# The last MLP's residual: the trunk's x is transposed one 512-column block per quarter in 64-row halves, and the vector engine adds it straight from PSUM

A Trainium2 kernel in raw Bass, reviewed for correctness before it was run.

## The reference

~~~python
import math
import jax, jax.numpy as jnp
from jax import lax
import numpy as np
D_MODEL = 2048
BATCH = 1
SEQ = 256
DEPTH = 2
CHUNK = 64
EPS = 1e-6
D_MIX = D_MODEL
D_LRU = D_MIX // 2
LRU_BLOCKS = 16
LRU_BLOCK = D_LRU // LRU_BLOCKS
CONV_WIDTH = 4
LRU_C = 8.0
HEAD_DIM = 64
N_Q_HEADS = (D_MIX - D_LRU) // HEAD_DIM
N_KV_HEADS = 2
Q_PER_KV = N_Q_HEADS // N_KV_HEADS
Q_DIM = N_Q_HEADS * HEAD_DIM
KV_DIM = N_KV_HEADS * HEAD_DIM
IN_COLS = 2 * D_LRU + Q_DIM + 2 * KV_DIM
WINDOW = 128
WINDOW_CHUNKS = WINDOW // CHUNK
S5_GROUP = 16
S5_GROUPS = D_MODEL // S5_GROUP
S5_STATE = 64
D_FF = 4 * D_MODEL
N_EVEN = (DEPTH + 1) // 2
N_ODD = DEPTH // 2
NEG_INF = -1e30
kernel_name = "hybrid_rglru_swa_sink_s5_trunk"
def rmsnorm(x, g):
    xf = x.astype(jnp.float32)
    y = xf * lax.rsqrt(jnp.mean(xf * xf, axis=-1, keepdims=True) + EPS) * g.astype(jnp.float32)
    return y.astype(x.dtype)
def _linear_combine(c1, c2):
    a1, b1 = c1
    a2, b2 = c2
    return a1 * a2, a2 * b1 + b2
def causal_depthwise_conv(x, w, b):
    L = x.shape[1]
    xp = jnp.pad(x, ((0, 0), (CONV_WIDTH - 1, 0), (0, 0)))
    y = b + xp[:, 0:L] * w[0]
    for k in range(1, CONV_WIDTH):
        y = y + xp[:, k:k + L] * w[k]
    return y
def rg_lru(x, w_a, b_a, w_x, b_x, lam):
    B_, L, _ = x.shape
    xf = x.astype(jnp.float32)
    xb = xf.reshape(B_, L, LRU_BLOCKS, LRU_BLOCK)
    r = jax.nn.sigmoid(jnp.einsum('blhi,hij->blhj', xb, w_a.astype(jnp.float32)).reshape(B_, L, D_LRU)
                       + b_a.astype(jnp.float32))
    i = jax.nn.sigmoid(jnp.einsum('blhi,hij->blhj', xb, w_x.astype(jnp.float32)).reshape(B_, L, D_LRU)
                       + b_x.astype(jnp.float32))
    log_a = -LRU_C * r * jax.nn.softplus(-lam.astype(jnp.float32))
    a = jnp.exp(log_a)
    u = jnp.sqrt(-jnp.expm1(2.0 * log_a)) * (i * xf)
    _, h = lax.associative_scan(_linear_combine, (a, u), axis=1)
    return h
def swa_sink_attention(q, k, v, q_gain, k_gain, sinks):
    B_, L = q.shape[:2]
    n_chunks = L // CHUNK
    q = rmsnorm(q.astype(jnp.float32), q_gain)
    k = rmsnorm(k.astype(jnp.float32), k_gain)
    v = v.astype(jnp.float32)
    qc = q.reshape(B_, n_chunks, CHUNK, N_KV_HEADS, Q_PER_KV, HEAD_DIM)
    def band(t):
        t = t.reshape(B_, n_chunks, CHUNK, N_KV_HEADS, HEAD_DIM)
        tp = jnp.pad(t, ((0, 0), (WINDOW_CHUNKS - 1, 0), (0, 0), (0, 0), (0, 0)))
        return jnp.concatenate([tp[:, s:s + n_chunks] for s in range(WINDOW_CHUNKS)], axis=2)
    kb, vb = band(k), band(v)
    chunk_idx = jnp.arange(n_chunks)[:, None]
    key_slot = jnp.arange(WINDOW_CHUNKS * CHUNK)[None, :] // CHUNK
    valid = chunk_idx >= (WINDOW_CHUNKS - 1 - key_slot)
    scores = jnp.einsum('bnqkgd,bnjkd->bnkgqj', qc, kb) * (HEAD_DIM ** -0.5)
    scores = jnp.where(valid[None, :, None, None, None, :], scores, NEG_INF)
    sink = sinks.astype(jnp.float32).reshape(N_KV_HEADS, Q_PER_KV)[None, None, :, :, None, None]
    m = jnp.maximum(jnp.max(scores, axis=-1, keepdims=True), sink)
    p = jnp.exp(scores - m)
    denom = jnp.sum(p, axis=-1, keepdims=True) + jnp.exp(sink - m)
    o = jnp.einsum('bnkgqj,bnjkd->bnqkgd', p / denom, vb)
    return o.reshape(B_, L, Q_DIM)
def s5_grouped(u, lam_re, lam_im, log_step, b_re, b_im, c_re, c_im, d_skip):
    B_, L, _ = u.shape
    uf = u.astype(jnp.float32).reshape(B_, L, S5_GROUPS, S5_GROUP)
    lam = lax.complex(lam_re.astype(jnp.float32), lam_im.astype(jnp.float32))
    step = jnp.exp(log_step.astype(jnp.float32))[:, None]
    lam_bar = jnp.exp(lam * step)
    b = lax.complex(b_re.astype(jnp.float32), b_im.astype(jnp.float32))
    b_bar = ((lam_bar - 1.0) / lam)[:, :, None] * b
    bu = jnp.einsum('blgh,gph->blgp', uf.astype(jnp.complex64), b_bar)
    a = jnp.broadcast_to(lam_bar, bu.shape)
    _, h = lax.associative_scan(_linear_combine, (a, bu), axis=1)
    c = lax.complex(c_re.astype(jnp.float32), c_im.astype(jnp.float32))
    y = jnp.real(jnp.einsum('blgp,ghp->blgh', h, c)) \
        + d_skip.astype(jnp.float32).reshape(S5_GROUPS, S5_GROUP) * uf
    return y.reshape(B_, L, D_MODEL)
def setup_inputs(seed: int = 0) -> dict:
    key = jax.random.key(seed)
    ks = jax.random.split(key, 32)
    f32 = jnp.float32
    nrm = lambda k, shape, s: jax.random.normal(k, shape, f32) * s
    x = jax.random.normal(ks[0], (BATCH, SEQ, D_MODEL), f32)
    mix_norm_e = 1.0 + nrm(ks[1], (N_EVEN, D_MODEL), 0.02)
    w_in_e = nrm(ks[2], (N_EVEN, D_MODEL, IN_COLS), D_MODEL ** -0.5)
    conv_w = nrm(ks[3], (N_EVEN, CONV_WIDTH, D_LRU), CONV_WIDTH ** -0.5)
    conv_b = nrm(ks[4], (N_EVEN, D_LRU), 0.01)
    lru_wa = nrm(ks[5], (N_EVEN, LRU_BLOCKS, LRU_BLOCK, LRU_BLOCK), LRU_BLOCK ** -0.5)
    lru_ba = nrm(ks[6], (N_EVEN, D_LRU), 0.01)
    lru_wx = nrm(ks[7], (N_EVEN, LRU_BLOCKS, LRU_BLOCK, LRU_BLOCK), LRU_BLOCK ** -0.5)
    lru_bx = nrm(ks[8], (N_EVEN, D_LRU), 0.01)
    a_pow = jax.random.uniform(ks[9], (N_EVEN, D_LRU), f32, 0.9, 0.999)
    s = a_pow ** (1.0 / LRU_C)
    lru_lambda = jnp.log(s) - jnp.log1p(-s)
    q_gain = 1.0 + nrm(ks[10], (N_EVEN, HEAD_DIM), 0.02)
    k_gain = 1.0 + nrm(ks[11], (N_EVEN, HEAD_DIM), 0.02)
    sinks = nrm(ks[12], (N_EVEN, N_Q_HEADS), 0.5)
    w_out_e = nrm(ks[13], (N_EVEN, D_MIX, D_MODEL), D_MIX ** -0.5)
    mix_norm_o = 1.0 + nrm(ks[14], (N_ODD, D_MODEL), 0.02)
    n_idx = jnp.broadcast_to(jnp.arange(S5_STATE, dtype=f32), (N_ODD, S5_GROUPS, S5_STATE))
    s5_lam_re = -0.5 + nrm(ks[15], (N_ODD, S5_GROUPS, S5_STATE), 0.01)
    s5_lam_im = jnp.pi * n_idx + nrm(ks[16], (N_ODD, S5_GROUPS, S5_STATE), 0.01)
    s5_log_step = jax.random.uniform(ks[17], (N_ODD, S5_GROUPS), f32, math.log(1e-3), math.log(1e-1))
    s5_b_re = nrm(ks[18], (N_ODD, S5_GROUPS, S5_STATE, S5_GROUP), (2 * S5_GROUP) ** -0.5)
    s5_b_im = nrm(ks[19], (N_ODD, S5_GROUPS, S5_STATE, S5_GROUP), (2 * S5_GROUP) ** -0.5)
    s5_c_re = nrm(ks[20], (N_ODD, S5_GROUPS, S5_GROUP, S5_STATE), 0.5)
    s5_c_im = nrm(ks[21], (N_ODD, S5_GROUPS, S5_GROUP, S5_STATE), 0.5)
    s5_d = nrm(ks[22], (N_ODD, D_MODEL), 1.0)
    w_glu = nrm(ks[23], (N_ODD, D_MODEL, 2 * D_MODEL), D_MODEL ** -0.5)
    ffn_norm = 1.0 + nrm(ks[24], (DEPTH, D_MODEL), 0.02)
    w_up = nrm(ks[25], (DEPTH, D_MODEL, D_FF), D_MODEL ** -0.5)
    w_down = nrm(ks[26], (DEPTH, D_FF, D_MODEL), D_FF ** -0.5)
    return {"x": x, "mix_norm_e": mix_norm_e, "w_in_e": w_in_e, "conv_w": conv_w, "conv_b": conv_b,
            "lru_wa": lru_wa, "lru_ba": lru_ba, "lru_wx": lru_wx, "lru_bx": lru_bx,
            "lru_lambda": lru_lambda, "q_gain": q_gain, "k_gain": k_gain, "sinks": sinks,
            "w_out_e": w_out_e, "mix_norm_o": mix_norm_o, "s5_lam_re": s5_lam_re,
            "s5_lam_im": s5_lam_im, "s5_log_step": s5_log_step, "s5_b_re": s5_b_re,
            "s5_b_im": s5_b_im, "s5_c_re": s5_c_re, "s5_c_im": s5_c_im, "s5_d": s5_d,
            "w_glu": w_glu, "ffn_norm": ffn_norm, "w_up": w_up, "w_down": w_down}
def reference(x, mix_norm_e, w_in_e, conv_w, conv_b, lru_wa, lru_ba, lru_wx, lru_bx, lru_lambda,
              q_gain, k_gain, sinks, w_out_e, mix_norm_o, s5_lam_re, s5_lam_im, s5_log_step,
              s5_b_re, s5_b_im, s5_c_re, s5_c_im, s5_d, w_glu, ffn_norm, w_up, w_down):
    B_, L, _ = x.shape
    split_at = [D_LRU, 2 * D_LRU, 2 * D_LRU + Q_DIM, 2 * D_LRU + Q_DIM + KV_DIM]
    for layer in range(DEPTH):
        j = layer // 2
        if layer % 2 == 0:
            h = rmsnorm(x, mix_norm_e[j])
            proj = h @ w_in_e[j]
            x_br, gate_br, q, k, v = jnp.split(proj, split_at, axis=-1)
            x_br = causal_depthwise_conv(x_br, conv_w[j], conv_b[j])
            y_lru = rg_lru(x_br, lru_wa[j], lru_ba[j], lru_wx[j], lru_bx[j], lru_lambda[j]) \
                * jax.nn.gelu(gate_br.astype(jnp.float32))
            y_att = swa_sink_attention(q.reshape(B_, L, N_Q_HEADS, HEAD_DIM),
                                       k.reshape(B_, L, N_KV_HEADS, HEAD_DIM),
                                       v.reshape(B_, L, N_KV_HEADS, HEAD_DIM),
                                       q_gain[j], k_gain[j], sinks[j])
            mixed = jnp.concatenate([y_lru, y_att], axis=-1).astype(x.dtype)
            x = x + mixed @ w_out_e[j]
        else:
            h = rmsnorm(x, mix_norm_o[j])
            y = s5_grouped(h, s5_lam_re[j], s5_lam_im[j], s5_log_step[j], s5_b_re[j], s5_b_im[j],
                           s5_c_re[j], s5_c_im[j], s5_d[j])
            g = jax.nn.gelu(y).astype(x.dtype) @ w_glu[j]
            val, gate = jnp.split(g, 2, axis=-1)
            x = x + val * jax.nn.sigmoid(gate)
        h = rmsnorm(x, ffn_norm[layer])
        x = x + jnp.square(jax.nn.relu(h @ w_up[layer])) @ w_down[layer]
    return x
_drawn_inputs = setup_inputs
def setup_inputs(seed=0):
    import zlib
    import numpy as np
    out = dict(_drawn_inputs(seed))
    spreads = {}
    factors = {'mix_norm_e': 6.058,
     'conv_b': 8.342,
     'lru_ba': 48.781,
     'lru_bx': 46.082,
     'q_gain': 8.0,
     'k_gain': 8.0,
     'sinks': 8.0,
     'mix_norm_o': 184.435,
     's5_lam_re': 200.0,
     'ffn_norm': 8.0}
    for name, (base, spread) in spreads.items():
        noise = np.random.default_rng([zlib.crc32(name.encode()), seed]).standard_normal(out[name].shape)
        drawn = base * np.exp(spread * noise) if base else spread * noise
        out[name] = __import__('jax').numpy.asarray(drawn.astype(out[name].dtype))
    for name, factor in factors.items():
        out[name] = (out[name] * factor).astype(out[name].dtype)
    return out
~~~

## The kernel before

This version passed the check below.

Parts that the change does not touch are left out, as marked.

~~~python
from contextlib import ExitStack, contextmanager
import math
import concourse.bass as bass
from concourse import mybir
F32 = mybir.dt.float32
F32R = mybir.dt.float32r
ACT = mybir.ActivationFunctionType
ALU = mybir.AluOpType
AX = mybir.AxisListType
P = 128
D = 2048
L = 256
KC = D // P
EPS = 1e-6
DL = D // 2
LC = DL // P
NKV = 2
NH = 2 * LC + NKV
HD = 64
CH = 64
NCH = L // CH
QKV0 = 2 * DL
LRU_C = 8.0
FF = 4 * D
QTR = FF // D
UK = 4
NU = KC // UK
TW = 2 * P
NT = 64
TPC = 4
SH = 16
CT = 4
NC4 = L // CT
NSLOT = 6
S_IN, S_OUT, S_DIR, S_COS, S_SIN, S_ALL = 0, 512, 1024, 1280, 1536, 2048
TWO_PI_INV = 1.0 / (2.0 * math.pi)
MAGIC = 1.5 * 2.0 ** 23
PI_HI = 6.28125
PI_MID = 0.0019350051879882812
PI_LO = 2.0 * math.pi - PI_HI - PI_MID
PI_CLAMP = 3.1415925
NP2 = 32 + NH
V_ALONE = 13
INPUTS_AHEAD = 6
P_Q = 0
P_KV = P_Q + 4
P_XB = P_KV + 1
P_GT = P_XB + 4
P_OUT = P_GT + 4
P_MLP0 = P_OUT + 8
P_GLU = P_MLP0 + 16 * QTR
P_MLP1 = P_GLU + 16
SLOT_SUM, SLOT_WIDE, SLOT_Q = 1, 4, 5
# ... lines 54 to 56 left out
N_PCOL = 120
C_BA, C_BX, C_LAM, C_QG, C_KG = 0, 8, 16, 24, 25
N_PCOL2 = 26
N_PAR = 20
# ... lines 61 to 77 left out
@contextmanager
def trips(eng, n, *per_trip):
    entry = [t.value for t, _ in per_trip]
    seen = [t.seen for t, _ in per_trip]
# ... lines 82 to 89 left out
def trunk_kernel(nc, x, mix_norm_e, w_in_e, conv_w, conv_b, lru_wa, lru_ba, lru_wx, lru_bx, lru_lambda,
# ... lines 91 to 94 left out
    with ctx:
        def sb(name, shape, dt=F32, on=ctx):
            return on.enter_context(nc.sbuf_tensor(name, shape, dt))
        def sem(name):
            return ctx.enter_context(nc.semaphore(name))
        par_d = nc.dram_tensor("s5_params", (KC, P, S_ALL), F32, kind="Internal").ap()
        u_d = nc.dram_tensor("s5_u", (KC, P, L), F32, kind="Internal").ap()
        y_d = nc.dram_tensor("s5_y_d", (KC, P, L), F32, kind="Internal").ap()
# ... lines 103 to 186 left out
        ps = ctx.enter_context(nc.psum_tensor("ps", [P, 4, 512], F32))
        px = ctx.enter_context(nc.psum_tensor("px", [P, 4, 512], F32))
# ... lines 189 to 266 left out
        d_loaded = sem("d_loaded")
        ct_mm = sem("ct_mm")
        ct_ready = sem("ct_ready")
        bp_ready = sem("bp_ready")
        cti_ident = sem("cti_ident")
        win_ready = sem("win_ready")
        kd1_ready = sem("kd1_ready")
        k_mm = sem("k_mm")
        kx_ready = sem("kx_ready")
        wout_ready = sem("wout_ready")
        uc_ready = sem("uc_ready")
        pp_zero = sem("pp_zero")
        last_squares = sem("last_squares")
        half_done = sem("half_done")
        half_crossed = sem("half_crossed")
        half_read = sem("half_read")
        half_final = sem("half_final")
        x_turned = sem("x_turned")
        x_moved = sem("x_moved")
        rss_ready = sem("rss_ready")
        us_ready = sem("us_ready")
        s5_v = sem("s5_v")
        s5_rot = sem("s5_rot")
        s5_z = sem("s5_z")
        s5_rho = sem("s5_rho")
        s5_g = sem("s5_g")
        s5_p = sem("s5_p")
        s5_sum = sem("s5_sum")
        s5_y = sem("s5_y")
        s5_ge = sem("s5_ge")
        s5_hi = sem("s5_hi")
        zeroed = sem("zeroed")
        block = ctx.enter_context(nc.Block())
        braw = bc[:, 0].rearrange("p k (j h) -> p k j h", h=SH)
        craw = bc[:, 1].rearrange("p k (c n) -> p k c n", c=KC)
        kshift = bc.rearrange("p w k (c n) -> p (w k) c n", c=KC)
        kdir = stg.rearrange("p b (c n) -> p (b c) n", n=TPC * HD)
        identg = ident.rearrange("p (t g h) -> p g t h", t=TPC, g=2)
        W = [s5w[:, k, :] for k in range(20)]
        step, a, hb, tmp, s2, c2, ac, ea, th = W[:9]
# ... lines 307 to 309 left out
        S = [ls[:, k, :] for k in range(6)]
# ... lines 311 to 340 left out
            return (u // 2, 2 + u % 2) if u < 8 else (u % 4, (u - 8) // 4)
        def out_banks(p):
            b = 2 * ((P_OUT + p) % 2)
            return ps[:, b:b + 2, :] if p < 2 else px[:, 2 * (p - 2):2 * (p - 2) + 2, :]
        def squares_of(j, c):
            return pt[:, j % 2].rearrange("p n q -> p (n q)")[:, c * L:c * L + L]
        def wide_root(half):
            return px[:, half // 2, (half % 2) * L:(half % 2) * L + L]
        def operands_behind(j):
            return ((0, 1), (2, 3), (4, 5, 6), (7,))[j]
        def inputs_beside(c):
            return {0: (6,), 1: (7, 8), 2: (9,), 3: (10, 11), 4: (12,), 5: (13, 14), 6: (15,)}.get(c, ())
        def sum_bank(n):
            return px[:, 0 if n == 3 else 3, 0:L]
        def prepared_at(c):
            return 4 + 41 * c // 15
        def wide(t, s):
            return t[:, s].rearrange("p (k a) n -> p k (a n)", k=2)
        def turned_x(b, h):
            return px[:, 2 * (b % 2) + h, :]
        def block_banks(g0, b):
            return 2 * ((g0 + b) % 2)
        def gain(col):
            return pcol[:, bass.ds(col, 1)]
        def double_pairs(eng, n_pairs, body, *per_pair, first=0, last=0):
            for j in range(first):
                body(j, j % 2)
            mid = (n_pairs - first - last) // 2
            if mid:
                with trips(eng, mid, *per_pair) as i:
                    body(i * 2 + first, 0)
                    body(i * 2 + (first + 1), 1)
            for j in range(n_pairs - last, n_pairs):
                body(j, j % 2)
        @block.sync
        def _(sp):
            def load_pair(g, wide, row0, col0, turn=0):
                for s in range(NU):
                    if not (isinstance(g, int) and g == 0):
                        sp.wait_ge(lo_split, (g - 1) * NU + (s + 1))
                    src = wide[bass.ds(row0 + (s + turn) % NU * UK * P, UK * P), bass.ds(col0, TW)]
                    sp.dma_start(raw[:, s], src.rearrange("(c p) n -> p c n", p=P)).then_inc(landed[s], 16)
            def load_block(g, src, row0, col0):
                for u in range(2 * NU):
                    sp.wait_ge(lo_split, (g - 1) * NU + (u + 1))
                    rows = src[bass.ds(row0 + u * 2 * P, 2 * P), bass.ds(col0, 512)]
                    sp.dma_start(wide(raw, u % NU), rows.rearrange("(c p) n -> p c n", p=P)).then_inc(landed[u % NU], 16)
            def load_mlp(g0, layer, quarters=QTR, blocks=False):
                with sp.Fori(0, quarters) as q:
                    with sp.Fori(0, 8) as j:
# ... lines 391 to 495 left out
            for b in range(3):
                sp.wait_ge(pair_read, g + 2 * (b + 1))
                sp.dma_start(frames[:, :, bass.ts(b, 512)], xin[:, :, bass.ts(b, 512)]).then_inc(out_stored, 16)
            for h in range(2):
                sp.wait_ge(pair_read, g + 7 + h)
                sp.dma_start(frames[:, h, bass.ts(3, 512)], xin[:, h, bass.ts(3, 512)]).then_inc(out_stored, 16)
            sp.wait_ge(out_stored, 16 * 5)
        @block.tensor
        def _(pe):
            mm = nc.tensor.matmul
            pe.wait_ge(consts, 1)
            pe.wait_ge(gain_loaded, 16)
            nc.tensor.transpose(px[:, 3, 0:KC], prow[0:KC, :], ident[0:KC, 0:KC]).then_inc(gain_t, 1)
            def channels_major(i):
                pe.wait_ge(x_loaded[i // 2], 16)
                if i >= 3:
                    pe.wait_ge(x_copied, i - 2)
                    pe.wait_ge(a1_ready, i - 2)
                for c in range(2):
                    for a in range(2):
                        last = nc.tensor.transpose(px[:, i % 3, c * L + a * P:c * L + a * P + P],
                                                   xin[:, a, bass.ts(2 * i + c, P)], ident[:, :])
                last.then_inc(xt_done, 1)
            def first_unit(u):
                s, h = divmod(u, 2)
                pe.wait_ge(lo_split, u + 1)
                pe.wait_ge(a1_ready, 2 * (s + 1))
                for t in range(2):
                    for c in range(UK):
                        k = s * UK + c
                        cols = slice(t * P, t * P + P)
                        mm(ps[:, 2 * h + t, :], Wh[:, u % NU, c, cols], A1[:, k, :], start=(k == 0), stop=False)
                        last = mm(ps[:, 2 * h + t, 0:L], Wl[:, u % NU, c, cols], A1[:, k, 0:L],
                                  start=False, stop=(k == KC - 1))
                last.then_inc(unit_done, 1)
            def token_block(g, d, at, freed, before=None, by_halves=False):
                pe.wait_ge(pair_read, freed)
                def products(u, h):
                    for c in range(2):
                        k = 2 * u + c
                        high = A2[:, k, h * P:h * P + P]
                        low = A2[:, k, L + h * P:L + h * P + P]
                        to = ps[:, d + h, :]
                        mm(to, high, wide(Wh, u % NU)[:, c], start=(k == 0), stop=False)
                        mm(to, high, wide(Wl, u % NU)[:, c], start=False, stop=False)
                        last = mm(to, low, wide(Wh, u % NU)[:, c], start=False, stop=(k == KC - 1))
                    return last
                for u in range(2 * NU):
                    pe.wait_ge(lo_split, g * NU + (u + 1))
                    pe.wait_ge(a2_ready, at + (u + 1))
                    if u == 0 and before:
                        before()
                    last = products(u, 0)
                    if not by_halves or u < NU:
                        products(u, 1).then_inc(unit_done, 1)
                if by_halves:
                    last.then_inc(half_done, 1)
                    for u in range(NU, 2 * NU):
                        products(u, 1).then_inc(unit_done, 1)
            def pair(g, d, A, ready=None, base=0, per_unit=0, turn=0, beside=None, freed=None):
                b = 2 * d
                if freed is not None:
                    pe.wait_ge(pair_read, freed)
                elif not (isinstance(g, int) and g < 2):
                    pe.wait_ge(pair_read, g - 1)
                for s in range(NU):
                    pe.wait_ge(lo_split, g * NU + (s + 1))
                    if ready is not None:
                        pe.wait_ge(ready, base + per_unit * (s + 1))
                    for t in range(2):
                        for c in range(UK):
                            n = s * UK + c
                            k = (n + turn * UK) % KC
                            cols = slice(t * P, t * P + P)
                            mm(ps[:, b + t, :], Wh[:, s, c, cols], A[:, k, :], start=(n == 0), stop=False)
                            last = mm(ps[:, b + t, 0:L], Wl[:, s, c, cols], A[:, k, 0:L], start=False, stop=(n == KC - 1))
# ... lines 572 to 574 left out
            def halved_pair(g, d, A):
                pe.wait_ge(pair_read, g - 1)
                for t, s in ((0, 0), (0, 1), (0, 2), (1, 0), (1, 1), (0, 3), (1, 2), (1, 3)):
                    if t == 0:
# ... lines 579 to 589 left out
            def channel_sum(n):
                pe.wait_ge(squared, 8 * n - (n > 3))
                mm(sum_bank(n), ones[:, :], ss[:, 0], start=True, stop=False)
                mm(sum_bank(n), ones[:, :], ss[:, 1], start=False, stop=True).then_inc(rms_sum, 1)
            def parameters():
                pe.wait_ge(gain_ready, 1)
# ... lines 596 to 716 left out
            for u in range(4 * NU):
                p, s = out_unit(u)
                if u == 0:
                    pe.wait_ge(pair_read, P_OUT - 1)
                if u == 2:
                    pe.wait_ge(pair_read, P_OUT)
                if u == 4:
                    pe.wait_ge(gates_sg, LC)
# ... lines 725 to 764 left out
            def prepare(n):
                if n == prepared_at(0):
                    s5_c_columns(0)
                for c in range(KC):
                    if n == prepared_at(c) + 1:
                        s5_rows_and_kernels(c)
                        if c + 1 < KC:
                            s5_c_columns(c + 1)
            def mlp(g0, a1_at, a1_unit, a2_at, norm, hook):
                def up(j, d, q=0, quarter0=True):
                    pair(q * 16 + j + g0, (g0 + d) % 2, A1, a1_ready, a1_at, a1_unit)
# ... lines 776 to 792 left out
            def s5_in(c):
                pe.wait_ge(us_ready, c + 1)
                pe.wait_ge(rows_loaded[c % NSLOT], 16 * (c // NSLOT + 1))
                if c == 1:
                    pe.wait_ge(pair_read, P_GLU)
                if 2 <= c < V_ALONE:
                    pe.wait_ge(s5_rot, c - 1)
# ... lines 800 to 809 left out
            def s5_out(c):
# ... lines 811 to 824 left out
                last.then_inc(s5_y, 1)
            def position_sum(squares, first, last):
                for j in range(CT):
                    done = mm(sum_bank(3)[:, 0:NC4], comb[:, (CT - j) % CT:(CT - j) % CT + P], squares[:, j::CT],
# ... lines 829 to 835 left out
            pe.wait_ge(last_squares, 2)
            position_sum(cross[:, (P_GLU - 1) % 2, 1], False, True).then_inc(rms_sum, 1)
            pe.wait_ge(rms_var, 3)
            def glu_piece(n):
                u, t = divmod(n, 2)
                s, d = glu_unit(u)
                if n == 0:
                    pe.wait_ge(pair_read, P_GLU)
                if n == 3:
                    pe.wait_ge(s5_rot, V_ALONE - 1)
# ... lines 846 to 848 left out
                for c in range(UK):
                    k = s * UK + c
                    cols = slice(t * P, t * P + P)
                    mm(ps[:, 2 * d + t, :], Wh[:, u % NU, c, cols], A2[:, k, :], start=(k == 0), stop=False)
                    last = mm(ps[:, 2 * d + t, 0:L], Wl[:, u % NU, c, cols], A2[:, k, 0:L],
                              start=False, stop=(k == KC - 1))
                if t == 1:
                    last.then_inc(unit_done, 1)
            s5_in(0)
            s5_in(1)
            for c in range(1, KC):
                if c + 1 < KC:
                    s5_in(c + 1)
                if c >= 2:
                    s5_out(c - 2)
                if c >= 10:
                    glu_piece(c - 10)
            s5_out(KC - 2)
            glu_piece(6)
            s5_out(KC - 1)
            for n in range(7, 4 * NU):
                glu_piece(n)
            for g in range(P_GLU + 2, P_MLP1):
                pair(g, g % 2, A2)
            def token_mlp(g0, a1_at, a1_unit, a2_at, norm):
                def turn_x(b):
                    if b >= 2:
                        pe.wait_ge(x_moved, b - 1)
                    for h in range(2):
                        for c in range(4):
                            last = nc.tensor.transpose(turned_x(b, h)[:, c * P:c * P + P], xT[:, 4 * b + c, h * P:h * P + P],
                                                       ident[:, :])
                    last.then_inc(x_turned, 1)
                for q in range(QTR):
                    for j in range(8):
                        g = q * 16 + j + g0
                        pair(g, g % 2, A1, a1_ready, a1_at, a1_unit, freed=g - 2 if q and j == 0 else None)
                        if q == 0 and j == 0:
                            channel_sum(norm)
                    for b in range(4):
                        g = q * 16 + (g0 + 8 + 2 * b)
                        token_block(g, block_banks(g0, b), q * 8 + a2_at, g - 2 if b else g - 1,
                                    before=(lambda: turn_x(b)) if q == 0 else None, by_halves=q == QTR - 1 and b == 3)
            token_mlp(P_MLP1, 16, 2, 64, 4)
        @block.scalar
        def _(act):
            fn = nc.scalar.activation
            act.dma_start(prow[0:KC, :], mix_norm_e[0].rearrange("(c p) -> c p", p=P)).then_inc(gain_loaded, 16)
            hi = Tally(op_hi)
            xf = Tally(x_final)
            hid = Tally(hid_ready)
            var = Tally(rms_var)
            root = Tally(rms_root)
            gate = Tally(gated)
            act.preload_act_table(ACT.Copy)
            def split(g, s):
                act.wait_ge(landed[s], (g + 1) * 16)
                if not (isinstance(g, int) and g == 0):
                    act.wait_ge(unit_done, (g - 1) * NU + (s + 1))
                fn(Wh[:, s], raw[:, s], ACT.Copy).then_inc(hi_split, 1)
            def cross_terms(d, banks=None):
                banks = ps[:, 2 * d:2 * d + 2, :] if banks is None else banks
                fn(cross[:, d], banks[:, :, L:2 * L], ACT.Copy).then_inc(crossed, 1)
            def pair(g, d, nxt=True, before=None, beside=None, late=0):
                if nxt:
                    for s in range(NU - late):
# ... lines 915 to 934 left out
            for i in range(KC // 2):
                act.wait_ge(xt_done, i + 1)
                src = px[:, i % 3, :].rearrange("p (c t) -> p c t", c=2)
                fn(xT[:, 2 * i:2 * i + 2, :], src, ACT.Copy).then_inc(x_copied, 1)
                for c in range(2):
                    last = fn(A1[:, 2 * i + c, 0:L], src[:, c], ACT.Copy, scale=gain(G_MIX0 + 2 * i + c))
# ... lines 941 to 944 left out
            for a in range(2):
                if a:
                    act.wait_ge(x_squares, a)
                fn(la.rearrange("p c t -> p (c t)"), xin[:, a, :], ACT.Square, accum_out=xsq[:, a:a + 1]).then_inc(x_squares, 1)
            split(2, 0)
            split(2, 1)
# ... lines 951 to 997 left out
            def beside(n):
# ... lines 999 to 1001 left out
                if n == SLOT_Q:
                    act.wait_ge(kd_ready, 1)
                    fn(kd[64:P, 0, :], kvT[0:64, 0, :], ACT.Copy).then_inc(kd_moved, 1)
                    fn(kd[0:64, 1, :], kvT[64:P, 0, :], ACT.Copy).then_inc(kd_moved, 1)
                i, odd = divmod(n - ATT0, 2)
                if odd and 0 <= i < LC:
# ... lines 1008 to 1057 left out
            for j in range(4):
                pair(P_OUT + 4 + j, (P_OUT + j) % 2, before=lambda: act.wait_ge(x_final, j + 3))
                for i in operands_behind(j):
                    operand_from_x(i, G_FF0)
            def half_cross_terms(d, n):
                act.wait_ge(half_done, n)
                fn(cross[:, d, 0], ps[:, 2 * d, L:2 * L], ACT.Copy).then_inc(half_crossed, 1)
            def rest_cross_terms(g, d):
                act.wait_ge(unit_done, (g + 1) * NU)
                fn(cross[:, d, 1], ps[:, 2 * d + 1, L:2 * L], ACT.Copy).then_inc(crossed, 1)
            def mlp(g0, hook, last_hook):
                def up(j, d, q=0, quarter0=True, beside=None):
# ... lines 1070 to 1101 left out
            def s5_b_rows(c):
# ... lines 1103 to 1105 left out
                fn(stg[:, c % 2, S_IN:S_OUT].rearrange("p (b t n) -> p b t n", b=2, t=2),
                   win_bank()[:, :, :, SH:SH + 2 * HD], ACT.Copy).then_inc(win_ready, 1)
            def prepare(n, s):
                for c in range(KC):
# ... lines 1110 to 1142 left out
            def s5_high(c):
                act.wait_ge(y_loaded[c % 4], 16 * (c // 4 + 1))
                fn(A2[:, c, 0:L], yt[:, c % 4, :], ACT.Copy).then_inc(s5_hi, 1)
            var.wait(act)
            root.inc(fn(rss[:, :], nv[:, 0:NC4], ACT.Sqrt))
# ... lines 1148 to 1165 left out
            def glu_gate(j, c):
                act.wait_ge(pair_read, j + (P_GLU + 1))
                gate.inc(fn(cross[:, c], cross[:, c], ACT.Sigmoid))
                xf.wait(act)
# ... lines 1170 to 1179 left out
            split(P_GLU + 2, 1)
            act.wait_ge(unit_done, (P_GLU + 2) * NU - 1)
            cross_terms(P_GLU % 2)
            split(P_GLU + 2, 2)
            act.wait_ge(unit_done, (P_GLU + 2) * NU)
            cross_terms((P_GLU + 1) % 2)
            split(P_GLU + 2, 3)
            glu_gate(1, (P_GLU + 1) % 2)
            with trips(act, 7, (hi, 1), (xf, 1), (gate, 1)) as i:
                glu(i * 2 + 2, 0)
                glu(i * 2 + 3, 1)
            def token_mlp(g0):
                def up(j, d, q=0):
                    pair(q * 16 + j + g0, (g0 + d) % 2,
                         before=rms if isinstance(q, int) and q == 0 and isinstance(j, int) and j == 0 else None)
                    hid.wait(act)
                    c = (g0 + d) % 2
                    hi.inc(fn(A2[:, bass.ds(j * 2, 2), 0:L], cross[:, c], ACT.Copy))
                def move_x(b):
                    act.wait_ge(x_turned, b + 1)
                    fn(xin[:, :, bass.ts(b, 512)], px[:, 2 * (b % 2):2 * (b % 2) + 2, :], ACT.Copy).then_inc(x_moved, 1)
                def downs(q, n=8):
                    for j in range(n):
                        for s in range(NU):
                            split(q * 16 + (g0 + 9 + j), s)
                            if isinstance(q, int) and q == 0 and j % 2 == 0 and s == 1:
                                move_x(j // 2)
                double_pairs(act, 8, up, (hi, 2), (hid, 2), first=2)
                downs(0)
                with trips(act, QTR - 2, (hi, 8), (hid, 8)) as q:
                    double_pairs(act, 8, lambda j, d: up(j, d, q + 1), (hi, 2), (hid, 2))
                    downs(q + 1)
                double_pairs(act, 8, lambda j, d: up(j, d, QTR - 1), (hi, 2), (hid, 2))
                downs(QTR - 1, 7)
            token_mlp(P_MLP1)
        @block.vector
        def _(dve):
            tt, ts, stt = nc.vector.tensor_tensor, nc.vector.tensor_scalar, nc.vector.scalar_tensor_tensor
            seq = Tally(dve_seq)
            hi = Tally(op_hi)
            sums = Tally(rms_sum)
            root = Tally(rms_root)
            gate = Tally(gated)
            def link(ins):
                seq.inc(ins)
                seq.again(dve)
            def split(g, s):
                dve.wait_ge(hi_split, g * NU + (s + 1))
                tt(Wl[:, s], raw[:, s], Wh[:, s].bitcast(F32), ALU.subtract).then_inc(lo_split, 1)
            def parameters():
# ... lines 1230 to 1233 left out
                nc.vector.tensor_copy(lcol[:, :, :], row[:, 146:146 + P].rearrange("p (k j) -> p k j", k=2))
                nc.vector.tensor_copy(scol[:, :], row[:, 274:274 + NT + LC]).then_inc(par_ready, 1)
                dve.wait_ge(par_ready, 1)
                link(nc.vector.tensor_reduce(idm[:, :], ident.rearrange("p (g h j) -> p j h g", g=2, j=CT)[:, CT - 1], AX.X,
# ... lines 1238 to 1240 left out
            dve.wait_ge(gain_t, 1)
            nc.vector.tensor_copy(pcol[:, 0:KC], px[:, 3, 0:KC]).then_inc(gain_ready, 1)
            dve.wait_ge(gain_ready, 1)
            for i in range(KC // 2):
                hi.wait(dve)
                dve.wait_ge(x_copied, i + 1)
                src = px[:, i % 3, :].rearrange("p (c t) -> p c t", c=2)
                for c in range(2):
                    k = 2 * i + c
                    last = stt(A1[:, k, L:2 * L], src[:, c], gain(G_MIX0 + k), A1[:, k, 0:L].bitcast(F32),
                               ALU.mult, ALU.subtract)
                last.then_inc(a1_ready, 1)
                if i % 2 == 1:
                    for u in (i - 1, i):
# ... lines 1255 to 1264 left out
            def rms():
                sums.wait(dve)
                ts(nv[:, :], sum_bank(sums.value), 1.0 / D, EPS, ALU.mult, ALU.add).then_inc(rms_var, 1)
                root.wait(dve)
                inv_root(nv[:, :], rs[:, :], nw[:, :])
            rs2 = rs[:, :].unsqueeze(1).to_broadcast([P, 2, L])
            def pair(g, d, nxt=True, before=None, beside=None, dest=None, late=0, after=None):
                if nxt:
                    for s in range(NU - late):
# ... lines 1274 to 1279 left out
            def evict(g, d, dest=None, banks=None, after=None):
                dve.wait_ge(crossed, g + 1 if after is None else after)
                banks = ps[:, 2 * d:2 * d + 2, :] if banks is None else banks
                tt(cross[:, d] if dest is None else dest, banks[:, :, 0:L], cross[:, d], ALU.add).then_inc(pair_read, 1)
                dve.wait_ge(pair_read, g + 1)
            def projection(g, d, dest, **kw):
                pair(g, d, **kw)
# ... lines 1287 to 1290 left out
            def operand_from_x(j, col):
                hi.wait(dve)
                for c in range(2):
                    k = bass.ds(j + c, 1)
                    last = stt(A1[:, k, L:2 * L], xT[:, k, :], gain(j + (col + c)), A1[:, k, 0:L].bitcast(F32),
                               ALU.mult, ALU.subtract)
                last.then_inc(a1_ready, 1)
            def s5_arguments(part):
                if part == 0:
# ... lines 1300 to 1316 left out
            def s5_inverses(part):
                if part == 0:
                    dve.wait_ge(s5_exp, 2)
                    link(ts(t1, th, -1.0, 1.0, ALU.mult, ALU.add))
                    nc.vector.reciprocal(t1, t1).then_inc(s5_inverse, 1)
                if part == 1:
                    link(tt(n2, lre, lre, ALU.mult))
                    link(tt(W[17], lim, lim, ALU.mult))
                    link(tt(n2, n2, W[17], ALU.add))
                    nc.vector.reciprocal(n2, n2).then_inc(s5_inverse, 1)
                if part == 2:
                    link(ts(S[2], S[1], 2.0, None, ALU.add))
                    nc.vector.reciprocal(S[2], S[2]).then_inc(s5_inverse, 1)
            def head_squares(j):
                if j >= 2:
# ... lines 1332 to 1337 left out
            for half in range(2):
                ts(sq[:, half, 0:P], ident[:, :], xsq[:, half:half + 1], None, ALU.mult).then_inc(squared, 4)
            split(2, 0)
            split(2, 1)
# ... lines 1342 to 1372 left out
            def attended(i):
                hi.wait(dve)
                tt(A2[:, LC + i, L:2 * L], px[:, 3, 0:L], A2[:, LC + i, 0:L].bitcast(F32), ALU.subtract)\
                    .then_inc(a2_ready, 1)
            def normed(i, half):
                return stt(qT[:, i], qT[:, i], pcol2[:, C_QG:C_QG + 1], wide_root(half), ALU.mult, ALU.mult)
            def beside(n):
# ... lines 1380 to 1390 left out
                if n == SLOT_WIDE:
# ... lines 1392 to 1394 left out
                    nc.vector.tensor_copy(kd[0:64, 0, :], kvT[0:64, 0, :])
                    nc.vector.tensor_copy(kd[64:P, 1, :], kvT[64:P, 0, :]).then_inc(kd_ready, 1)
                    normed(0, 0)
                    normed(1, 1).then_inc(q_normed, 1)
# ... lines 1399 to 1446 left out
            def lru_low(h):
                for c in range(4 * h, 4 * h + 4):
                    hi.wait(dve)
                    tt(A2[:, c, L:2 * L], gT[:, c], A2[:, c, 0:L].bitcast(F32), ALU.subtract).then_inc(a2_ready, 1)
            last_gate()
# ... lines 1452 to 1481 left out
            def up(g0, j, d, q=0, quarter0=True, beside=None, after=None):
# ... lines 1483 to 1486 left out
                stt(cross[:, c], cross[:, c], 0.0, cross[:, c], ALU.max, ALU.mult).then_inc(hid_ready, 1)
                hi.wait(dve)
                k = bass.ds(j * 2, 2)
                tt(A2[:, k, L:2 * L], cross[:, c], A2[:, k, 0:L].bitcast(F32), ALU.subtract).then_inc(a2_ready, 1)
            def mlp(g0, hook):
# ... lines 1492 to 1495 left out
                def halved_down(j, d):
# ... lines 1497 to 1500 left out
                    for h in range(2):
                        xs = xT[:, 2 * j + h, :]
                        dve.wait_ge(crossed if h else half_crossed, g + 1 if h else 1)
                        tt(cross[:, c, h], ps[:, 2 * c + h, 0:L], cross[:, c, h], ALU.add).then_inc(pair_read if h else half_read, 1)
                        dve.wait_ge(pair_read if h else half_read, g + 1 if h else 1)
                        tt(xs, xs, cross[:, c, h], ALU.add).then_inc(x_final if h else half_final, 1)
                        dve.wait_ge(x_final if h else half_final, 8 * QTR + 8 if h else 1)
                        tt(cross[:, c, h], xs, xs, ALU.mult).then_inc(last_squares, 1)
                for q in range(QTR - 1):
                    for j in range(8):
                        up(g0, j, j % 2, q, q == 0, beside=lambda s: hook(q * 16 + j, s))
                    for j in range(8):
                        down(j, j % 2, q, beside=lambda s: hook(q * 16 + 8 + j, s))
                double_pairs(dve, 8, lambda j, d: up(g0, j, d, QTR - 1, False), (hi, 2), (seq, 2))
                double_pairs(dve, 8, lambda j, d: halved_down(j, d) if isinstance(j, int) and j == 7 else down(j, d, QTR - 1),
                             last=2)
            def token_mlp(g0):
                def token_up(j, d, q=0):
                    up(g0, j, d, q, isinstance(q, int) and q == 0, after=q * 8 + j + (g0 + 1))
                def block_read(b, h, q):
                    to = xin[:, h, bass.ts(b, 512)]
                    tt(to, ps[:, block_banks(g0, b) + h, :], to, ALU.add).then_inc(pair_read, 1)
                def downs(q):
                    for b in range(4):
                        g = q * 16 + (g0 + 8 + 2 * b)
                        last = isinstance(q, int) and q == QTR - 1 and b == 3
                        for u in range(NU if last else 2 * NU):
                            split(g + 1 + u // NU, u % NU)
                        if last:
                            dve.wait_ge(half_done, 2)
                            block_read(b, 0, q)
                        dve.wait_ge(unit_done, (g + 2) * NU)
                        if isinstance(q, int) and q == 0:
                            dve.wait_ge(x_moved, b + 1)
                        for h in range(1 if last else 0, 2):
                            block_read(b, h, q)
                double_pairs(dve, 8, token_up, (hi, 2), (seq, 2), first=2)
                downs(0)
                with trips(dve, QTR - 2, (hi, 8), (seq, 8)) as q:
                    double_pairs(dve, 8, lambda j, d: token_up(j, d, q + 1), (hi, 2), (seq, 2))
                    downs(q + 1)
                double_pairs(dve, 8, lambda j, d: token_up(j, d, QTR - 1), (hi, 2), (seq, 2))
                downs(QTR - 1)
            def prepare(n, s):
                for c in range(KC):
                    if n == prepared_at(c) + 2 and s == 2:
                        dve.wait_ge(win_ready, c + 1)
                        dve.wait_ge(kd1_ready, c + 1)
                        to = kx[:, c].rearrange("p (b t h) -> p b t h", b=2, t=2)
                        diagonal = kd1[:, c % 2].rearrange("p (b t) h -> p b t h", b=2)
                        link(tt(to, win_bank()[:, :, :, 0:SH], diagonal, ALU.add))
                        tt(to, win_bank()[:, :, :, SH + 2 * HD:2 * SH + 2 * HD], to, ALU.add).then_inc(kx_ready, 1)
            mlp(P_MLP0, prepare)
            sums.wait(dve)
            ts(nv[:, 0:NC4], sum_bank(3)[:, 0:NC4], 1.0 / D, EPS, ALU.mult, ALU.add).then_inc(rms_var, 1)
            root.wait(dve)
            inv_root(nv[:, 0:NC4], rss[:, :], nw[:, 0:NC4], done=rss_ready)
            split(P_GLU, 2)
            split(P_GLU, 3)
            def s5_rotate(c):
                dve.wait_ge(s5_v, c + 1)
# ... lines 1562 to 1609 left out
        def _(pool):
# ... lines 1611 to 1625 left out
            pool.wait_ge(consts, 1)
            def rows(col, src, n):
                pool.dma_start(prow[col:col + n, :], src.rearrange("(c p) -> c p", p=P)).then_inc(par_loaded, 16)
            def rows2(col, src, n):
# ... lines 1630 to 1839 left out
            def c_powers(c):
# ... lines 1841 to 1849 left out
                tt(to[:, :, 0], t4[:, 0], t4[:, 1], ALU.add)
                tt(to[:, :, 1], t4[:, 2], t4[:, 3], ALU.subtract).then_inc(wout_ready, 1)
            def store(c):
                pool.wait_ge(win_ready, c + 1)
                pool.wait_ge(wout_ready, c + 1)
                pool.dma_start(par_d[c], stg[:, c % 2, :]).then_inc(stg_stored[c % 2], 16)
            for g in range(2):
                own = slice(64 * g, 64 * g + 64)
                nc.gpsimd.tensor_copy(cti[own, :, :, SH:SH + HD].rearrange("p b t n -> p (b t) n"),
                                      ident[own, own].unsqueeze(1).to_broadcast([64, 2 * TPC, HD])).then_inc(cti_ident, 1)
            pool.wait_ge(cti_ident, 2)
            b_powers(0)
# ... lines 1862 to 1935 left out
_INS = ["x", "mix_norm_e", "w_in_e", "conv_w", "conv_b", "lru_wa", "lru_ba", "lru_wx", "lru_bx", "lru_lambda",
        "q_gain", "k_gain", "sinks", "w_out_e", "mix_norm_o", "s5_lam_re", "s5_lam_im", "s5_log_step",
        "s5_b_re", "s5_b_im", "s5_c_re", "s5_c_im", "s5_d", "w_glu", "ffn_norm", "w_up", "w_down"]
_OUTS = [((1, L, D), "float32")]
def kernel(**inputs):
# ... lines 1941 to 1946 left out
    for name in _INS:
        a = _np.ascontiguousarray(inputs[name])
        arrays[f"in_{name}_dram"] = a
        args.append(nc.dram_tensor(f"in_{name}_dram", a.shape, _mybir.dt.from_np(a.dtype), kind="ExternalInput").ap())
    for i, (shape, dtype) in enumerate(_OUTS):
        dt = _mybir.dt.from_np(_np.dtype(dtype))
        args.append(nc.dram_tensor(f"out_{i}_dram", shape, dt, kind="ExternalOutput").ap())
# ... lines 1954 to 1958 left out
~~~

## The change

The last MLP accumulates its token-major output in `xin`, and the residual x has to be turned from channel-major `xT` into that layout. The new version spreads the turning over the four quarters, one 512-column block each. It uses transposes of 64 rows, so that the two row halves of the array can run side by side into two `px` banks. The scalar engine's copy from `px` to `xin` goes away: quarter 0 stores its products by plain copy, and VectorE adds the turned x to block q in quarter q. VectorE's quarter loop is unrolled in Python so that each quarter can carry its own block.

~~~diff
--- before.py
+++ after.py
@@ -281,9 +281,9 @@
         half_crossed = sem("half_crossed")
         half_read = sem("half_read")
         half_final = sem("half_final")
         x_turned = sem("x_turned")
-        x_moved = sem("x_moved")
+        x_added = sem("x_added")
         rss_ready = sem("rss_ready")
         us_ready = sem("us_ready")
         s5_v = sem("s5_v")
         s5_rot = sem("s5_rot")
@@ -355,10 +355,10 @@
         def prepared_at(c):
             return 4 + 41 * c // 15
         def wide(t, s):
             return t[:, s].rearrange("p (k a) n -> p k (a n)", k=2)
-        def turned_x(b, h):
-            return px[:, 2 * (b % 2) + h, :]
+        def turned_x(q, f):
+            return px[:, 2 * (q % 2) + f, :]
         def block_banks(g0, b):
             return 2 * ((g0 + b) % 2)
         def gain(col):
             return pcol[:, bass.ds(col, 1)]
@@ -527,9 +527,9 @@
                         mm(ps[:, 2 * h + t, :], Wh[:, u % NU, c, cols], A1[:, k, :], start=(k == 0), stop=False)
                         last = mm(ps[:, 2 * h + t, 0:L], Wl[:, u % NU, c, cols], A1[:, k, 0:L],
                                   start=False, stop=(k == KC - 1))
                 last.then_inc(unit_done, 1)
-            def token_block(g, d, at, freed, before=None, by_halves=False):
+            def token_block(g, d, at, freed, by_halves=False):
                 pe.wait_ge(pair_read, freed)
                 def products(u, h):
                     for c in range(2):
                         k = 2 * u + c
@@ -542,10 +542,8 @@
                     return last
                 for u in range(2 * NU):
                     pe.wait_ge(lo_split, g * NU + (u + 1))
                     pe.wait_ge(a2_ready, at + (u + 1))
-                    if u == 0 and before:
-                        before()
                     last = products(u, 0)
                     if not by_halves or u < NU:
                         products(u, 1).then_inc(unit_done, 1)
                 if by_halves:
@@ -870,26 +868,33 @@
                 glu_piece(n)
             for g in range(P_GLU + 2, P_MLP1):
                 pair(g, g % 2, A2)
             def token_mlp(g0, a1_at, a1_unit, a2_at, norm):
-                def turn_x(b):
-                    if b >= 2:
-                        pe.wait_ge(x_moved, b - 1)
+                def turn_x(q):
+                    pe.wait_ge(a1_ready, a1_at + a1_unit * NU)
+                    if q >= 2:
+                        pe.wait_ge(x_added, q - 1)
                     for h in range(2):
                         for c in range(4):
-                            last = nc.tensor.transpose(turned_x(b, h)[:, c * P:c * P + P], xT[:, 4 * b + c, h * P:h * P + P],
-                                                       ident[:, :])
+                            for f in range(2):
+                                rows = slice(64 * f, 64 * f + 64)
+                                last = nc.tensor.transpose(turned_x(q, f)[:, (4 * h + c) * 64:(4 * h + c) * 64 + 64],
+                                                           xT[rows, 4 * q + c, h * P:h * P + P], ident[rows, rows])
                     last.then_inc(x_turned, 1)
                 for q in range(QTR):
+                    if q:
+                        turn_x(q)
                     for j in range(8):
                         g = q * 16 + j + g0
                         pair(g, g % 2, A1, a1_ready, a1_at, a1_unit, freed=g - 2 if q and j == 0 else None)
                         if q == 0 and j == 0:
                             channel_sum(norm)
+                            pe.wait_ge(rms_var, 4)
+                            turn_x(0)
                     for b in range(4):
                         g = q * 16 + (g0 + 8 + 2 * b)
                         token_block(g, block_banks(g0, b), q * 8 + a2_at, g - 2 if b else g - 1,
-                                    before=(lambda: turn_x(b)) if q == 0 else None, by_halves=q == QTR - 1 and b == 3)
+                                    by_halves=q == QTR - 1 and b == 3)
             token_mlp(P_MLP1, 16, 2, 64, 4)
         @block.scalar
         def _(act):
             fn = nc.scalar.activation
@@ -1194,17 +1199,12 @@
                          before=rms if isinstance(q, int) and q == 0 and isinstance(j, int) and j == 0 else None)
                     hid.wait(act)
                     c = (g0 + d) % 2
                     hi.inc(fn(A2[:, bass.ds(j * 2, 2), 0:L], cross[:, c], ACT.Copy))
-                def move_x(b):
-                    act.wait_ge(x_turned, b + 1)
-                    fn(xin[:, :, bass.ts(b, 512)], px[:, 2 * (b % 2):2 * (b % 2) + 2, :], ACT.Copy).then_inc(x_moved, 1)
                 def downs(q, n=8):
                     for j in range(n):
                         for s in range(NU):
                             split(q * 16 + (g0 + 9 + j), s)
-                            if isinstance(q, int) and q == 0 and j % 2 == 0 and s == 1:
-                                move_x(j // 2)
                 double_pairs(act, 8, up, (hi, 2), (hid, 2), first=2)
                 downs(0)
                 with trips(act, QTR - 2, (hi, 8), (hid, 8)) as q:
                     double_pairs(act, 8, lambda j, d: up(j, d, q + 1), (hi, 2), (hid, 2))
@@ -1517,31 +1517,41 @@
             def token_mlp(g0):
                 def token_up(j, d, q=0):
                     up(g0, j, d, q, isinstance(q, int) and q == 0, after=q * 8 + j + (g0 + 1))
                 def block_read(b, h, q):
-                    to = xin[:, h, bass.ts(b, 512)]
-                    tt(to, ps[:, block_banks(g0, b) + h, :], to, ALU.add).then_inc(pair_read, 1)
+                    to, bank = xin[:, h, bass.ts(b, 512)], ps[:, block_banks(g0, b) + h, :]
+                    if q:
+                        tt(to, bank, to, ALU.add).then_inc(pair_read, 1)
+                    else:
+                        nc.vector.tensor_copy(to, bank).then_inc(pair_read, 1)
+                def add_x(q):
+                    dve.wait_ge(x_turned, q + 1)
+                    for f in range(2):
+                        to = xin[:, :, bass.ts(q, 512)].rearrange("p h (c f n) -> p h c f n", c=4, f=2)[:, :, :, f]
+                        last = tt(to, turned_x(q, f).rearrange("p (h c n) -> p h c n", h=2, c=4), to, ALU.add)
+                    last.then_inc(x_added, 1)
                 def downs(q):
+                    if q:
+                        add_x(q)
                     for b in range(4):
                         g = q * 16 + (g0 + 8 + 2 * b)
-                        last = isinstance(q, int) and q == QTR - 1 and b == 3
+                        last = q == QTR - 1 and b == 3
                         for u in range(NU if last else 2 * NU):
                             split(g + 1 + u // NU, u % NU)
+                        if q and b == q:
+                            dve.wait_ge(x_added, q + 1)
                         if last:
                             dve.wait_ge(half_done, 2)
                             block_read(b, 0, q)
                         dve.wait_ge(unit_done, (g + 2) * NU)
-                        if isinstance(q, int) and q == 0:
-                            dve.wait_ge(x_moved, b + 1)
                         for h in range(1 if last else 0, 2):
                             block_read(b, h, q)
-                double_pairs(dve, 8, token_up, (hi, 2), (seq, 2), first=2)
-                downs(0)
-                with trips(dve, QTR - 2, (hi, 8), (seq, 8)) as q:
-                    double_pairs(dve, 8, lambda j, d: token_up(j, d, q + 1), (hi, 2), (seq, 2))
-                    downs(q + 1)
-                double_pairs(dve, 8, lambda j, d: token_up(j, d, QTR - 1), (hi, 2), (seq, 2))
-                downs(QTR - 1)
+                        if q == 0 and b == 0:
+                            dve.wait_ge(pair_read, g + 2)
+                            add_x(0)
+                for q in range(QTR):
+                    double_pairs(dve, 8, lambda j, d: token_up(j, d, q), (hi, 2), (seq, 2), first=0 if q else 2)
+                    downs(q)
             def prepare(n, s):
                 for c in range(KC):
                     if n == prepared_at(c) + 2 and s == 2:
                         dve.wait_ge(win_ready, c + 1)
~~~

## The check

The check is the build for the chip, then a run in the instruction-level simulator with its race detector on. The run must end, and the outputs must be finite and agree with the reference within bounds. The ways it can end:

A. it passes
B. a data race: two accesses to the same memory (SBUF, PSUM or DRAM) that nothing orders, a PSUM bank conflict among them
C. a semaphore race: a wait that different increments can meet, or an increment or clear that is not ordered with a wait and can change what the wait sees
D. deadlock or hang: instructions wait on each other for ever, whether the build finds the cycle, the simulator stops, or the run times out
E. NaN or inf turns up in an output or on the way
F. wrong values: finite, but they differ from the reference by more than the check allows
G. a read of memory that was never written or still holds another tile's data, or an access out of bounds
H. the build refuses the kernel: no space, an operand or instruction that the hardware rules do not allow, or a check of the builder such as low-precision accumulation
I. the chip stops the program with an error

## The review, before the run

**Layout.** `turn_x(q)` puts `xT[64f+n, 4q+c, 128h+t]` at partition t, column `(4h+c)*64+n` of bank `2*(q%2)+f`. `add_x` reads that bank as `p h c n` and adds it to `xin[t, h, 512q+128c+64f+n]`. That column is channel (4q+c)·128+64f+n of token 128h+t, so the mapping is right. Eight pieces of 64 fill exactly 512 columns.

**Operands.** `xT[rows, ...]` and `ident[rows, rows]` start on the same partition, 0 or 64, and all are F32. The output is [128, 64], the same form as the existing `prow[0:KC, :]` transpose. In `add_x`, `tt` has one PSUM input and three free dimensions. Input and output in `xin` are the same pattern.

**Row tiles.** The Trainium skill's PSUM page says two row tiles must not write one bank at the same time. Here f=0 and f=1 go to different banks.

**`px` banks 0 and 1, now written much earlier.** `turn_x(0)` follows `pe.wait_ge(rms_var, 4)`. By then VectorE has passed all S5 and GLU work and has waited on `hi_split` for pair g0+1. That also orders ScalarE's earlier `px` reads.

**`px` bank 3.** `channel_sum(4)` writes it and VectorE's `rms` reads it, with `rms_var` incremented on that read. `turn_x(1)` comes later on PE.

**`px` reuse.** Quarter 2 waits `x_added >= 1` and quarter 3 waits `x_added >= 2`. These are `add_x(0)` and `add_x(1)`, the last readers of those bank pairs.

**Deadlock at `rms_var`.** Norms 1, 2 and 3 (the `pe.wait_ge(rms_var, 3)` after `position_sum`) come first, so the fourth is this one. VectorE reaches `rms` after the splits of g0+1. Those need ScalarE's splits, which need `unit_done` of pair g0. PE has already issued that pair and the sum. Nothing waits on PE beyond this point.

**Other waits.** `add_x(q)` needs `x_turned >= q+1`, and PE issues `turn_x(q)` before quarter q's first pair, or just after it for q=0. `a1_at + a1_unit*NU` is 24, which pair g0 already required. No loop closes.

**`xin` on VectorE:**
- Block 0, quarter 0: `tensor_copy`, then `dve.wait_ge(pair_read, g + 2)` with g=g0+8. Eight ups and two half blocks give g0+10, so the wait covers both copies.
- Block q, q≥1: the previous quarter's writes are covered by the `pair_read` wait in each `evict` of the ups. `add_x(q)` is covered by `dve.wait_ge(x_added, q + 1)` at b == q.
- Block 0 in quarter 1 reads what `add_x(0)` wrote, with no direct `x_added` wait before it. Later VectorE instructions increment `pair_read`, and the ups wait on those values. In-order completion therefore closes it, as the code already assumes wherever `last.then_inc` covers earlier instructions.
- f=0 and f=1 touch disjoint columns. The old version already had unordered, interleaved but disjoint accesses to `xin` by ScalarE and VectorE.
- Each block gets x once: block q in quarter q. Quarter 0 overwrites, so what `xin` held before does not leak in.

**First write of `xin` moved from ScalarE to VectorE.** VectorE's `hi_split` waits, plus `unit_done`, cover everything ScalarE had ordered before its copy.

**Unrolled loop.** For q=0 there are 2 ups plus 3 trips of 2; for later quarters, 4 trips of 2. Apart from the `rms` in the first, each up uses one `hi` and one `seq`, so the tallies match the old 8 per quarter. `after = q*8+j+g0+1` holds for an integer q. `quarter0` is true only for q=0, so `rms` runs once.

**Store.** SP waits on `pair_read`, and the last write to every block is still a `block_read` of quarter 3. Its count is unchanged. `x_moved` has no user left in the code shown.

**Numerics.** F32 transposes and one reordered F32 sum.

The least trusted place is the 64-row transposes starting at partition 64. Next is the `add_x(0)` to quarter 1 block 0 dependency, which rests on in-order completion.

Chances: A 88%, B 4%, C 1%, D 2%, E 0.5%, F 2%, G 0.5%, H 1.5%, I 0.5%.

Forecast: A

## The result

The version passed the check. It also gave the right result on a Trainium2 chip.

## An earlier try

An earlier version of this change deadlocked:

~~~text
DeadlockException: Deadlock detected!
simulate(): machine quiescent with 14 timeline(s) still parked — deadlock:
  core 0 I-15768: parked on SemWait { wait: SyncWait { sync_type: semaphore, id: 148, ant_name: Some("unit_done"), wait_mode: sem_ge_imm, wait_value: Some(409), wait_reg: None }, receive_overhead_ns: 8 }
  core 0 I-15770: parked on DeviceAcquire { device: Engine { engine: Activation, component: WAIT_STAGE }, role: OTHER, parts: DeviceParts { mask: 65535, mode: 0 } }
  core 0 I-18497: parked on SemWait { wait: SyncWait { sync_type: semaphore, id: 146, ant_name: Some("hi_split"), wait_mode: sem_ge_imm, wait_value: Some(413), wait_reg: None }, receive_overhead_ns: 7 }
  core 0 I-18499: parked on DeviceAcquire { device: Engine { engine: DVE, component: WAIT_STAGE }, role: OTHER, parts: DeviceParts { mask: 65535, mode: 0 } }
  core 0 I-18501: parked on DeviceAcquire { device: Engine { engine: DVE, component: WAIT_STAGE }, role: OTHER, parts: DeviceParts { mask: 65535, mode: 0 } }
  core 0 I-18503: parked on DeviceAcquire { device: Engine { engine: DVE, component: WAIT_STAGE }, role: OTHER, parts: DeviceParts { mask: 65535, mode: 0 } }
[cut]
~~~

From that version to this one:

~~~diff
--- before.py
+++ after.py
@@ -350,20 +350,20 @@
             return ((0, 1), (2, 3), (4, 5, 6), (7,))[j]
         def inputs_beside(c):
             return {0: (6,), 1: (7, 8), 2: (9,), 3: (10, 11), 4: (12,), 5: (13, 14), 6: (15,)}.get(c, ())
         def sum_bank(n):
             return px[:, 0 if n == 3 else 3, 0:L]
         def prepared_at(c):
             return 4 + 41 * c // 15
         def wide(t, s):
             return t[:, s].rearrange("p (k a) n -> p k (a n)", k=2)
-        def turned_x(b, h):
-            return px[:, 2 * (b % 2) + h, :]
+        def turned_x(q, f):
+            return px[:, 2 * (q % 2) + f, :]
         def block_banks(g0, b):
             return 2 * ((g0 + b) % 2)
         def gain(col):
             return pcol[:, bass.ds(col, 1)]
         def double_pairs(eng, n_pairs, body, *per_pair, first=0, last=0):
             for j in range(first):
                 body(j, j % 2)
             mid = (n_pairs - first - last) // 2
             if mid:
@@ -871,30 +871,30 @@
             def token_mlp(g0, a1_at, a1_unit, a2_at, norm):
                 def turn_x(q):
                     pe.wait_ge(a1_ready, a1_at + a1_unit * NU)
                     if q >= 2:
                         pe.wait_ge(x_added, q - 1)
                     for h in range(2):
                         for c in range(4):
                             for f in range(2):
                                 rows = slice(64 * f, 64 * f + 64)
-                                last = nc.tensor.transpose(turned_x(q, h)[:, c * P + 64 * f:c * P + 64 * f + 64],
+                                last = nc.tensor.transpose(turned_x(q, f)[:, (4 * h + c) * 64:(4 * h + c) * 64 + 64],
                                                            xT[rows, 4 * q + c, h * P:h * P + P], ident[rows, rows])
                     last.then_inc(x_turned, 1)
                 for q in range(QTR):
                     if q:
                         turn_x(q)
                     for j in range(8):
                         g = q * 16 + j + g0
                         pair(g, g % 2, A1, a1_ready, a1_at, a1_unit, freed=g - 2 if q and j == 0 else None)
                         if q == 0 and j == 0:
                             channel_sum(norm)
-                            pe.wait_ge(rms_var, 5)
+                            pe.wait_ge(rms_var, 4)
                             turn_x(0)
                     for b in range(4):
                         g = q * 16 + (g0 + 8 + 2 * b)
                         token_block(g, block_banks(g0, b), q * 8 + a2_at, g - 2 if b else g - 1,
                                     by_halves=q == QTR - 1 and b == 3)
             token_mlp(P_MLP1, 16, 2, 64, 4)
         @block.scalar
         def _(act):
             fn = nc.scalar.activation
@@ -1519,21 +1519,21 @@
                     up(g0, j, d, q, isinstance(q, int) and q == 0, after=q * 8 + j + (g0 + 1))
                 def block_read(b, h, q):
                     to, bank = xin[:, h, bass.ts(b, 512)], ps[:, block_banks(g0, b) + h, :]
                     if q:
                         tt(to, bank, to, ALU.add).then_inc(pair_read, 1)
                     else:
                         nc.vector.tensor_copy(to, bank).then_inc(pair_read, 1)
                 def add_x(q):
                     dve.wait_ge(x_turned, q + 1)
-                    for h in range(2):
-                        to = xin[:, h, bass.ts(q, 512)]
-                        last = tt(to, turned_x(q, h), to, ALU.add)
+                    for f in range(2):
+                        to = xin[:, :, bass.ts(q, 512)].rearrange("p h (c f n) -> p h c f n", c=4, f=2)[:, :, :, f]
+                        last = tt(to, turned_x(q, f).rearrange("p (h c n) -> p h c n", h=2, c=4), to, ALU.add)
                     last.then_inc(x_added, 1)
                 def downs(q):
                     if q:
                         add_x(q)
                     for b in range(4):
                         g = q * 16 + (g0 + 8 + 2 * b)
                         last = q == QTR - 1 and b == 3
                         for u in range(NU if last else 2 * NU):
                             split(g + 1 + u // NU, u % NU)
~~~

## Why

**The count on `rms_var`.** Code order on PE in quarter 0 is `pair(g0)`, `channel_sum(norm)`, `pe.wait_ge(rms_var, 4)`, `turn_x(0)`, and then the pair g0+1. VectorE raises `rms_var` in `rms()`, which waits for that sum. The position sum before the S5 phase is followed by `pe.wait_ge(rms_var, 3)`, so the norm of the last MLP gives the fourth increment.

The earlier try settles the number, because it had `pe.wait_ge(rms_var, 5)` at this place. With P_MLP1 = 101 and NU = 4, pair 101 ends at `unit_done` 408. ScalarE's `split(103, 0)` waits for 409, the first unit of pair 102, and that unit stands behind the wait in PE's code. VectorE's `split(103, 0)` waits for `hi_split` 413, which comes from that ScalarE split. So VectorE waited for ScalarE, ScalarE for PE, and PE for a fifth increment that no code shown makes. PE's own line is not in the cut log. The other difference between the two versions changes banks and address patterns and touches no wait, so it does not explain the stop.

**Two row halves and one bank.** The earlier try sent f=0 and f=1 into the same bank, one after the other. The Trainium skill's "PSUM — Partial Sum Buffer" page says different row tiles must not write one bank × quadrant at the same time. `turned_x(q, f)` now gives each half its own bank. The earlier try stopped before `turn_x(0)`, so what its layout would have done was not run.

**The index map.** Column `(4h+c)*64+n` of half f's bank, `2*(q%2)+f`, goes to `xin[:, h, 512q+128c+64f+n]` through the `p h c f n` view. Both sides follow the order h, c, n. Swapping h and c on one side alone would have added x to the wrong tokens and channels (not run).

**Reuse of `px`.** Quarters 2 and 3 wait for `x_added` at 1 and 2, the adds that read the same bank pair last. `turn_x(1)` overwrites bank 3, which held the sum. The earlier wait for `rms_var` 4 covers that read, because the increment sits on the instruction that reads `sum_bank`.

**`xin` on VectorE.** In quarter 0, `dve.wait_ge(pair_read, g + 2)` with g = 109 asks for 111: 101 pairs, 8 ups and 2 half blocks. One less would leave the second copy uncovered (not run). In quarters 1 to 3, `dve.wait_ge(x_added, q + 1)` at `b == q` stands between the add and the block read of that block. Quarter 1's read of block 0 has no direct wait. It follows `add_x(0)` through later VectorE increments of `pair_read` that the ups wait on, and the race detector accepted this.

**One x per block.** Quarter 0 stores by `tensor_copy`, so what `xin` held before is dropped, and each `add_x(q)` touches only block q.

The evidence does not settle whether every new wait is needed. The wait on `x_added` before `turn_x(2)`, for one, may already follow from `pair_read`. No run with a wait left out is shown. Earlier uses of `px` in the S5 phase lie partly in lines left out, and for those the passing run decides.

## On a chip

The version also gave the right result on a Trainium2 chip. A simulator pass alone may leave open whether concurrent row tiles collide in PSUM, which by the skill page can raise an error or give silently wrong sums. The code keeps the two halves in separate banks, and nothing shown says whether the simulator would have caught the shared bank.

## The review in hindsight

The forecast was right. The step that decided it was the count: "Norms 1, 2 and 3 (the `pe.wait_ge(rms_var, 3)` after `position_sum`) come first, so the fourth is this one." The earlier try, with 5 in that place, deadlocked, and the counts in the log place PE at that wait. The log also bears out the order the review gave, with VectorE past the splits of g0+1 and parked at `hi_split` 413, in the next pair.

The paragraph on row tiles named the other point on which the two versions differ, and gave the reason for one bank per half.

One small flaw remains. "Nothing waits on PE beyond this point" is worded too widely, since ScalarE's splits of pair g0+2 do wait on `unit_done` from PE's pair g0+1; the argument needed only that VectorE's `rms` does not. The closure of quarter 1's block 0 rests on both things the review named, the `pair_read` waits of the ups and in-order completion. The Trainium skill's "VectorE: DVE Perf Modes" page says that program order alone does not make a same-engine read after write safe, so the argument cannot do without the waits.

## What to carry to other kernels

When a new wait is put on a counter that several earlier phases raise, count every increment up to that point, and ask whether the next one needs work that stands behind the wait. One too many stopped the kernel here, and the two engines whose lines the log shows were waiting on other semaphores.
